# A change to a kernel

A Trainium2 kernel in Tile for eight cores. Each change is traced through the code before it is run; then its result is given, and at the end why.

## The inputs

From the reference program:

~~~python
D_MODEL = 2048
BATCH = 1
SEQ = 512
DEPTH = 1
MIX_WIDTH = D_MODEL
ATTN_WIDTH = MIX_WIDTH // 2
CONV_WIDTH = MIX_WIDTH - ATTN_WIDTH
N_HEADS = 8
HEAD_DIM = ATTN_WIDTH // N_HEADS
QK_DIM = HEAD_DIM // 2
CONV_K = 3
D_FF = ((8 * D_MODEL + 3 * 256 - 1) // (3 * 256)) * 256
N_BUCKETS = 32
MAX_DISTANCE = 128
Q_BLOCK = 128
NORM_EPS = 1e-6
SUBLN_EPS = 1e-5
IN_COLS = 3 * ATTN_WIDTH + 3 * CONV_WIDTH
kernel_name = "hybrid_diffattn_shortconv_sandwich"
_drawn_inputs = setup_float32
def setup_float32(seed: int = 0) -> dict:
    key = jax.random.key(0)
    ks = jax.random.split(key, 20)
    f32 = jnp.float32
    nrm = lambda k, shape, s: jax.random.normal(k, shape, f32) * s
    gain = lambda k, shape: 1.0 + 0.05 * jax.random.normal(k, shape, f32)
    return {
        "x": jax.random.normal(ks[0], (BATCH, SEQ, D_MODEL), f32),
        "w_in": nrm(ks[1], (DEPTH, D_MODEL, IN_COLS), D_MODEL ** -0.5),
        "w_out": nrm(ks[2], (DEPTH, MIX_WIDTH, D_MODEL), MIX_WIDTH ** -0.5),
        "lambda_q1": nrm(ks[3], (DEPTH, QK_DIM), 0.1),
        "lambda_k1": nrm(ks[4], (DEPTH, QK_DIM), 0.1),
        "lambda_q2": nrm(ks[5], (DEPTH, QK_DIM), 0.1),
        "lambda_k2": nrm(ks[6], (DEPTH, QK_DIM), 0.1),
        "subln_gain": gain(ks[7], (DEPTH, HEAD_DIM)),
        "conv_w": nrm(ks[8], (DEPTH, CONV_K, CONV_WIDTH), CONV_K ** -0.5),
        "conv_norm_gain": gain(ks[9], (DEPTH, CONV_WIDTH)),
        "rel_bias": nrm(ks[10], (N_BUCKETS, N_HEADS), 0.5),
        "w_gate": nrm(ks[11], (DEPTH, D_MODEL, D_FF), D_MODEL ** -0.5),
        "w_up": nrm(ks[12], (DEPTH, D_MODEL, D_FF), D_MODEL ** -0.5),
        "w_down": nrm(ks[13], (DEPTH, D_FF, D_MODEL), D_FF ** -0.5),
        "norm_mix_pre": gain(ks[14], (DEPTH, D_MODEL)),
        "norm_mix_post": gain(ks[15], (DEPTH, D_MODEL)),
        "norm_ffn_pre": gain(ks[16], (DEPTH, D_MODEL)),
        "norm_ffn_post": gain(ks[17], (DEPTH, D_MODEL)),
    }
def setup_float32(seed=0):
    import zlib
    import numpy as np
    out = dict(_drawn_inputs(seed))
    spreads = {}
    factors = {'lambda_q1': 3.938, 'lambda_k1': 2.858, 'lambda_q2': 8.0}
    for name, (base, spread) in spreads.items():
        noise = np.random.default_rng([zlib.crc32(name.encode()), seed]).standard_normal(out[name].shape)
        drawn = base * np.exp(spread * noise) if base else spread * noise
        out[name] = __import__('jax').numpy.asarray(drawn.astype(out[name].dtype))
    for name, factor in factors.items():
        out[name] = (out[name] * factor).astype(out[name].dtype)
    return out
def setup_inputs():
    return {k: jnp.asarray(v).astype(jnp.bfloat16) for k, v in setup_float32(0).items()}
~~~

## The kernel

This version passes the check below.

~~~python
import math
import numpy as np
import ml_dtypes
import concourse.bass as bass
from concourse import mybir
BF = mybir.dt.bfloat16
F32 = mybir.dt.float32
ALU = mybir.AluOpType
ACT = mybir.ActivationFunctionType
AX = mybir.AxisListType
NOSYNC = mybir.DependencyInfo(mybir.DependencyClass.NoSync, mybir.DependencyReason.DATA)
SYNC = mybir.DependencyInfo(mybir.DependencyClass.Sync, mybir.DependencyReason.DATA)
GROUPS = [list(range(8))]
ALL = ("core_a", "core_b", "hbm")
D = 2048
S = 512
P = 128
KT = D // P
FF = 704
NEG = -1e30
def input_shard_spec():
    return {
        "w_gate": (None, None, ALL),
        "w_up": (None, None, ALL),
        "w_down": (None, ALL, None),
        "conv_w": (None, None, ALL),
        "conv_norm_gain": (None, ALL),
    }
def _bucket(n):
    n = max(n, 0)
    if n < 16:
        return n
    v = np.float32(np.log(np.float32(n) / np.float32(16.0))) / np.float32(math.log(8.0)) * np.float32(16.0)
    return min(16 + int(v), 31)
def kernel(tc, ins, outs):
    nc = tc.nc
    out = outs[0]
    ident_np = np.eye(P, dtype=np.float32)
    anti_np = ident_np[::-1].copy()
    sel_np = np.zeros((P, 2, 32), np.float32)
    for r in range(8):
        for a in range(16):
            for h in range(2):
                sel_np[r * 16 + a, h, h * 16 + a] = 1.0
    cb_np = np.concatenate([anti_np, sel_np.reshape(P, 64), np.ones((P, P), np.float32)], axis=1)
    bsel_np = np.zeros((P, P), np.float32)
    for i in range(P):
        for j in range(P):
            if i % 16 == j % 16:
                bsel_np[i, j] = 1.0
    oh_np = np.zeros((33, 384), np.float32)
    for m in range(384):
        dist = 255 - m
        if dist >= 0:
            oh_np[_bucket(dist), m] = 1.0
        else:
            oh_np[32, m] = 1.0
    id_d = nc.inline_tensor(ident_np.astype(ml_dtypes.bfloat16), name="idf")
    cb_d = nc.inline_tensor(cb_np.astype(ml_dtypes.bfloat16), name="cbf")
    bsel_d = nc.inline_tensor(bsel_np, name="bsel")
    oh_d = nc.inline_tensor(oh_np.astype(ml_dtypes.bfloat16), name="onehot")
    bias_d = nc.dram_tensor("bias_scratch", [1, 384], BF)
    x, w_in, w_out = ins["x"], ins["w_in"], ins["w_out"]
    import contextlib
    with contextlib.ExitStack() as st:
        cp = st.enter_context(tc.sbuf_pool(name="cp", bufs=1))
        wk = st.enter_context(tc.sbuf_pool(name="wk", bufs=2))
        ps = st.enter_context(tc.psum_pool(name="ps", bufs=4))
        def bank(name, dtype=F32):
            return ps.tile([P, 512 if dtype == F32 else 1024], dtype, name=name, tag="ps", bufs=4)
        def acc(name):
            return ps.tile([P, 512], F32, name=name, tag="acc", bufs=4)
        chain = []
        def wload(dst, src, depth=2):
            d = nc.sync.dma_start(out=dst, in_=src)
            if len(chain) >= depth:
                tc.add_manual_dep(d.ins, chain[-depth].ins.name, SYNC, reason="bound the loads in flight")
            chain.append(d)
        def gain(nm):
            g = cp.tile([P, 256], BF, name="g_" + nm)
            src = ins[nm][0, :].rearrange("(q o f) -> q o f", q=8, o=1)
            nc.sync.dma_start(out=g[:], in_=src.broadcast_to([8, 16, 256]))
            return g
        nc.scalar.preload_act_table_set("natural_log_exp_and_others")
        ident = cp.tile([P, P], BF, name="ident")
        nc.sync.dma_start(out=ident[:], in_=id_d[:])
        ident = ident[:]
        g16 = cp.tile([KT, P], BF, name="g16")
        nc.scalar.dma_start(out=g16[:], in_=ins["norm_mix_pre"][0, :].rearrange("(k p) -> k p", p=P))
        xn = cp.tile([P, 4, D], BF, name="xn", tag="rs")
        def load_x(t, c0=0, c1=D):
            if t < 2:
                nc.sync.dma_start(out=xn[:, t, c0:c1], in_=x[0, t * P:(t + 1) * P, c0:c1])
            else:
                wload(xn[:, t, c0:c1], x[0, t * P:(t + 1) * P, c0:c1])
        load_x(0, 0, 1024)
        load_x(0, 1024, D)
        load_x(1)
        spid = nc.sync.partition_id()
        gpid = nc.gpsimd.partition_id()
        cb = cp.tile([P, 320], BF, name="cb")
        nc.scalar.dma_start(out=cb[:], in_=cb_d[:])
        anti, sel, ones = cb[:, 0:128], cb[:, 128:192], cb[:, 192:320]
        wi = cp.tile([P, 6, KT, 128], BF, name="wi", tag="big")
        def load_wi(i, k0, k1):
            src = w_in[0, k0 * P:k1 * P, bass.ds(spid * 128 + 1024 * i, 128)]
            wload(wi[:, i, k0:k1, :], src.rearrange("(k p) f -> p k f", p=P))
        for k0 in (0, 8):
            for i in (0, 1, 2):
                load_wi(i, k0, k0 + 8)
        load_x(2)
        load_x(3)
        for k0 in (0, 8):
            for i in (4, 5, 3):
                load_wi(i, k0, k0 + 8)
        oh = cp.tile([33, 384], BF, name="oh")
        nc.scalar.dma_start(out=oh[:], in_=oh_d[:])
        rb = cp.tile([33, 1], BF, name="rb")
        nc.vector.memset(rb[:], NEG)
        nc.gpsimd.dma_start(out=rb[0:32, :], in_=ins["rel_bias"][:, bass.ds(gpid, 1)])
        lamt = cp.tile([P, 4, 64], BF, name="lamt")
        for i, nm in enumerate(("lambda_q1", "lambda_k1", "lambda_q2", "lambda_k2")):
            nc.gpsimd.dma_start(out=lamt[:, i, :], in_=ins[nm].broadcast_to([P, 64]))
        cw = cp.tile([P, 3], BF, name="cw")
        nc.gpsimd.dma_start(out=cw[:], in_=ins["conv_w"][0].rearrange("k c -> c k"))
        cg = cp.tile([P, 1], BF, name="cg")
        nc.gpsimd.dma_start(out=cg[:], in_=ins["conv_norm_gain"].rearrange("o c -> c o"))
        sg = cp.tile([P, 1], BF, name="sg")
        nc.gpsimd.dma_start(out=sg[:], in_=ins["subln_gain"].rearrange("o c -> c o"))
        xt = cp.tile([P, 4, 256], BF, name="xt")
        for t in range(4):
            src = x[0, bass.ds(spid * 16 + t * 128, 16), :]
            nc.sync.dma_start(out=xt[:, t, :], in_=src.rearrange("a (q f) -> q a f", q=8))
        bsel = cp.tile([P, P], F32, name="bsel")
        nc.sync.dma_start(out=bsel[:], in_=bsel_d[:])
        wo = cp.tile([P, 2, D], BF, name="wo")
        for i in range(2):
            wload(wo[:, i, :], w_out[0, bass.ds(spid * 128 + 1024 * i, 128), :])
        g_mix_post = gain("norm_mix_post")
        g_ffn_pre = gain("norm_ffn_pre")
        g_ffn_post = gain("norm_ffn_post")
        wg = cp.tile([P, KT, FF], BF, name="wg")
        wu = cp.tile([P, KT, FF], BF, name="wu")
        for c0, c1 in ((0, 256), (256, 512), (512, 704)):
            for k0 in range(0, KT, 8):
                for w_sb, nm in ((wg, "w_gate"), (wu, "w_up")):
                    src = ins[nm][0, k0 * P:(k0 + 8) * P, c0:c1]
                    wload(w_sb[:, k0:k0 + 8, c0:c1], src.rearrange("(k p) f -> p k f", p=P))
        warm = cp.tile([P, 512], BF, name="warm")
        nc.vector.memset(warm[:], 0.0)
        onesf = cp.tile([P, P], F32, name="onesf")
        nc.vector.memset(onesf[:], 1.0)
        nhalf = cp.tile([P, 1], F32, name="nhalf")
        nc.vector.memset(nhalf[:], -0.5)
        eps6 = cp.tile([P, 1], F32, name="eps6")
        nc.vector.memset(eps6[:], 1e-6)
        eps5 = cp.tile([P, 1], F32, name="eps5")
        nc.vector.memset(eps5[:], 1e-5)
        def rstd_act(ssq, n, eps, w=1, name="r"):
            ln = wk.tile([P, w], F32, name=name + "ln", bufs=2)
            nc.scalar.activation(ln[:], ssq, ACT.Ln, scale=1.0 / n, bias=eps[:, 0:1])
            r = wk.tile([P, w], F32, name=name + "rs", bufs=2)
            nc.scalar.activation(r[:], ln[:], ACT.Exp, scale=-0.5)
            return r
        def rstd_pow(ssq, n, eps, name="r"):
            ms = wk.tile([P, 1], F32, name=name + "ms", bufs=2)
            nc.vector.tensor_scalar(ms[:], ssq, 1.0 / n, eps, op0=ALU.mult, op1=ALU.add)
            r = wk.tile([P, 1], F32, name=name + "rs", bufs=2)
            nc.gpsimd.tensor_tensor(r[:], ms[:], nhalf[:], op=ALU.pow)
            return r
        def row_ssq(src, name):
            junk = wk.tile([P, 256], BF, name="junk", bufs=2)
            ss = wk.tile([P, 1], F32, name=name + "ss", bufs=2)
            nc.scalar.activation(junk[:], src, ACT.Square, accum_out=ss[:])
            pb = bank(name + "pb")
            nc.tensor.matmul(pb[:, 0:1], lhsT=bsel[:], rhs=ss[:], start=True, stop=True)
            return pb[:, 0:1]
        def send(cc, sem, dst, src, **pat):
            inc = cc.remote_dma_broadcast_einops(dst, src, remote_sem=sem, **pat)
            cc.wait_inc(sem, inc, acquire=[dst])
            return cc.last_trigger
        def sum_rows(rs, name):
            po = bank(name + "po")
            for h in range(2):
                for s in range(4):
                    q = 2 * s + h
                    nc.tensor.matmul(po[32 * s:32 * s + 32, 0:256], lhsT=sel[:, h * 32:(h + 1) * 32],
                                     rhs=rs[:, q * 256:(q + 1) * 256], start=(h == 0), stop=(h == 1),
                                     tile_position=(0, 32 * s), skip_group_check=True)
            return po
        hx = cp.tile([P, KT, S], BF, name="hx", tag="hx")
        h2 = cp.tile([P, 4, 8, 256], BF, name="h2")
        cr = cp.tile([8, S], F32, name="cr")
        bias_ps = bank("biasps")
        c0t = cp.tile([1, 1], F32, name="c0t")
        crow = cp.tile([1, 384], BF, name="crow")
        hank = cp.tile([P, 256], BF, name="hank")
        nlam = cp.tile([P, 1], F32, name="nlam")
        sg8 = cp.tile([P, 1], F32, name="sg8")
        cwf = cp.tile([P, 3], F32, name="cwf")
        cgf = cp.tile([P, 1], F32, name="cgf")
        def bias_table():
            nc.tensor.matmul(bias_ps[0:1, 0:384], lhsT=rb[:], rhs=oh[:], start=True, stop=True)
            nc.vector.tensor_copy(c0t[:], bias_ps[0:1, 0:1])
            nc.vector.tensor_scalar(crow[:], bias_ps[0:1, 0:384], c0t[:, 0:1], None, op0=ALU.subtract)
            src = crow[0:1, 0:384]
            src = bass.AP(src.tensor, src.offset, [src.ap[0], [1, P], [1, 256]])
            nc.gpsimd.dma_start(out=hank[:], in_=src)
        def small_values(after):
            lp = cp.tile([P, 2, 64], F32, name="lp")
            first = nc.vector.tensor_tensor(lp[:, 0, :], lamt[:, 0, :], lamt[:, 1, :], op=ALU.mult)
            nc.vector.tensor_tensor(lp[:, 1, :], lamt[:, 2, :], lamt[:, 3, :], op=ALU.mult)
            later(first, after)
            ls = cp.tile([P, 2], F32, name="ls")
            nc.vector.tensor_reduce(ls[:], lp[:], axis=AX.X, op=ALU.add)
            le = cp.tile([P, 2], F32, name="le")
            nc.scalar.activation(le[:], ls[:], ACT.Exp)
            nc.vector.scalar_tensor_tensor(nlam[:], le[:, 1:2], -0.2, le[:, 0:1], op0=ALU.add, op1=ALU.subtract)
            for i_ in (nc.vector.tensor_scalar(sg8[:], sg[:], 0.8, None, op0=ALU.mult),
                       nc.vector.tensor_copy(cwf[:], cw[:]), nc.vector.tensor_copy(cgf[:], cg[:])):
                later(i_, first)
        gT = cp.tile([P, KT], F32, name="gT")
        ss0 = cp.tile([P, 4], F32, name="ss0")
        ss4 = cp.tile([P, 2, 4], F32, name="ss4")
        R = cp.tile([P, S], F32, name="R")
        R2 = cp.tile([P, S], F32, name="R2")
        def xpose(t):
            ts_ = slice(t * P, (t + 1) * P)
            for k0, k1 in ((0, 5), (5, 10), (10, 16)):
                n = (k1 - k0) * P
                pt = bank("xpt", BF)
                for k in range(k0, k1):
                    nc.tensor.transpose(pt[:, (k - k0) * P:(k - k0 + 1) * P], xn[:, t, k * P:(k + 1) * P], ident)
                if k0 == 10:
                    for k in range(k0, k1):
                        last = nc.scalar.activation(hx[:, k, ts_], pt[:, (k - k0) * P:(k - k0 + 1) * P], ACT.Copy, scale=gT[:, k:k + 1])
                else:
                    nc.vector.tensor_tensor(hx[:, k0:k1, ts_], pt[:, 0:n].rearrange("p (k f) -> p k f", f=P),
                                            gT[:, k0:k1].rearrange("p (k o) -> p k o", o=1).broadcast_to([P, k1 - k0, P]), op=ALU.mult)
            return last
        def later(ins_, after):
            tc.add_manual_dep(ins_.ins, after.ins.name, NOSYNC, reason="keep the order")
        def xstat_task(t):
            for j in range(4):
                junk = wk.tile([P, 512], BF, name="xjunk2", bufs=2)
                nc.scalar.activation(junk[:], xn[:, t, j * 512:(j + 1) * 512], ACT.Square, accum_out=ss4[:, t - 2, j:j + 1])
                yield 1.2
            nc.vector.tensor_reduce(ss0[:, t:t + 1], ss4[:, t - 2, :], axis=AX.X, op=ALU.add)
            mark(("ss", t), 0.3)
            yield 0.3
        def xrms_task():
            yield has(("ss", 2), ("ss", 3))
            xrms(1)
        def xstat(t, after):
            junk = wk.tile([P, D], BF, name="xjunk", tag="mp", bufs=2)
            sq = nc.scalar.activation(junk[:], xn[:, t, :], ACT.Square, accum_out=ss0[:, t:t + 1])
            later(sq, after)
        def xrms(g):
            sl = slice(g * 256, g * 256 + 256)
            dgs = wk.tile([P, 256], F32, name="dgs", bufs=1)
            for i in range(2):
                last = nc.vector.tensor_scalar(dgs[:, i * P:(i + 1) * P], ident, ss0[:, 2 * g + i:2 * g + i + 1], None, op0=ALU.mult)
            pr = bank("xr")
            nc.tensor.matmul(pr[:, 0:256], lhsT=onesf[:], rhs=dgs[:], start=True, stop=True)
            ln = wk.tile([P, 256], F32, name="xln", bufs=1)
            nc.scalar.activation(ln[:], pr[:, 0:256], ACT.Ln, scale=1.0 / D, bias=eps6[:, 0:1])
            nc.scalar.activation(R[:, sl], ln[:], ACT.Exp, scale=-0.5)
            nc.scalar.activation(R2[:, sl], ln[:], ACT.Exp, scale=-1.0)
            return last
        def mov(h, t0, nt, kt):
            q, b = divmod(kt, 2)
            off = b * 128 + q * 16
            if h is hx:
                return h[:, kt, t0 * P:(t0 + nt) * P]
            return h[:, t0:t0 + nt, :, off:off + 16]
        qT = cp.tile([P, S], BF, name="qT")
        kT = cp.tile([P, S], BF, name="kT")
        v = cp.tile([P, 4, P], BF, name="v")
        u = cp.tile([P, 2 + S], F32, name="u")
        nc.vector.memset(u[:, 0:2], 0.0)
        aT = cp.tile([P, 4, P], BF, name="aT")
        cT = cp.tile([P, 4, P], BF, name="cT")
        class Plan:
            def __init__(self):
                self.now, self.side, self.n = 0.0, [], 0
            def add(self, gen, delay=0.0):
                self.side.append([self.now + delay, self.n, gen])
                self.n += 1
            def step(self, e):
                before = self.now
                try:
                    d = next(e[2])
                    if callable(d):
                        e[0] = d
                    else:
                        e[0] = self.now + d
                except StopIteration:
                    self.side.remove(e)
            def ready(self, e):
                return e[0]() if callable(e[0]) else e[0] <= self.now
            def run_ready(self):
                while True:
                    r = [e for e in self.side if self.ready(e)]
                    if not r:
                        return
                    self.step(min(r, key=lambda e: e[1]))
            def dense(self, fn, cost):
                self.run_ready()
                fn()
                self.now += cost
            def until(self, cond):
                self.run_ready()
                while not cond():
                    times = [e[0] for e in self.side if not callable(e[0])]
                    assert times, "nothing left to wait for"
                    self.now = max(self.now, min(times))
                    self.run_ready()
        plan = Plan()
        done = {}
        def has(*keys):
            return lambda: all(done.get(k, 1e9) <= plan.now for k in keys)
        def mark(key, delay=0.0):
            done[key] = plan.now + delay
        def wake(delay):
            def g():
                yield delay
            plan.add(g())
        COL = 1 / 1950.0
        def mm_units(units, n):
            for u in units:
                plan.dense(u, n * COL)
        def pieces(p_of, ws, t0, nt, kn):
            n = nt * P
            def unit(i, p_, k0):
                for kt in range(k0, k0 + kn):
                    nc.tensor.matmul(p_, lhsT=wi[:, i, kt, :], rhs=mov(hx, t0, nt, kt), start=(kt == 0 and i not in (1, 5)), stop=(kt == KT - 1), skip_group_check=True)
            for k0 in range(0, KT, 8):
                for i in ws:
                    for k in range(k0, k0 + 8, kn):
                        yield lambda i=i, k=k: unit(i, p_of[i], k)
        def proj_qkv(t0, nt, kn=8):
            n = nt * P
            sl = slice(t0 * P, t0 * P + n)
            qk, pv = acc("pqk"), acc("pv")
            p_of = {0: qk[:, 0:n], 1: qk[:, 256:256 + n], 2: pv[:, 0:n]}
            for fn in pieces(p_of, (0, 1, 2), t0, nt, kn):
                yield fn, kn * n * COL
            nc.vector.scalar_tensor_tensor(qT[:, sl], p_of[0], 0.125, R[:, sl], op0=ALU.mult, op1=ALU.mult)
            nc.vector.tensor_tensor(kT[:, sl], p_of[1], R[:, sl], op=ALU.mult)
            vT = wk.tile([P, 256], BF, name="vT", bufs=2)
            nc.vector.tensor_tensor(vT[:, 0:n], p_of[2], R[:, sl], op=ALU.mult)
            def vtask():
                yield 1.2
                pt = bank("vpt", BF)
                for i in range(nt):
                    nc.tensor.transpose(pt[:, i * P:(i + 1) * P], vT[:, i * P:(i + 1) * P], ident)
                nc.vector.tensor_copy(v[:, t0:t0 + nt, :], pt[:, 0:n])
                mark(("qkv", t0 // 2))
            plan.add(vtask())
        def proj_conv(t0, nt, kn=8):
            n = nt * P
            g = t0 // 2
            o = t0 * P
            sl = slice(o, o + n)
            ch, pg = acc("pch"), acc("pgb")
            p_of = {4: ch[:, 0:n], 5: ch[:, 256:256 + n], 3: pg[:, 0:n]}
            for j, fn in enumerate(pieces(p_of, (4, 5, 3), t0, nt, kn)):
                if j == 5 * 8 // kn:
                    gc = wk.tile([P, 256], F32, name="gc", bufs=2)
                    nc.vector.tensor_tensor(gc[:, 0:n], p_of[4], R2[:, sl], op=ALU.mult)
                    nc.vector.tensor_tensor(u[:, 2 + o:2 + o + n], p_of[5], gc[:, 0:n], op=ALU.mult)
                    y = wk.tile([P, 256], F32, name="y", bufs=2)
                    nc.vector.tensor_scalar(y[:, 0:n], u[:, 2 + o:2 + o + n], cwf[:, 2:3], None, op0=ALU.mult)
                    nc.vector.scalar_tensor_tensor(y[:, 0:n], u[:, 1 + o:1 + o + n], cwf[:, 1:2], y[:, 0:n], op0=ALU.mult, op1=ALU.add)
                    nc.vector.scalar_tensor_tensor(y[:, 0:n], u[:, o:o + n], cwf[:, 0:1], y[:, 0:n], op0=ALU.mult, op1=ALU.add)
                    nc.gpsimd.tensor_tensor(y[:, 0:n], y[:, 0:n], R[:, sl], op=ALU.mult)
                yield fn, kn * n * COL
            c = wk.tile([P, 256], F32, name="c", bufs=2)
            nc.vector.tensor_tensor(c[:, 0:n], p_of[3], y[:, 0:n], op=ALU.mult)
            c2 = wk.tile([P, 256], BF, name="c2", bufs=2)
            nc.scalar.activation(c2[:, 0:n], c[:, 0:n], ACT.Square)
            def task():
                yield 1.3
                pss = bank("pss")
                nc.tensor.matmul(pss[0:1, 0:n], lhsT=ones[:, 0:1], rhs=c2[:, 0:n], start=True, stop=True)
                css = wk.tile([1, 256], F32, name="css", bufs=2)
                nc.scalar.copy(css[:, 0:n], pss[0:1, 0:n])
                send(c1, sem_c[g], cr[:, o:o + n], css[:, 0:n], repeat="R p f -> S (R p) f")
                yield 2.6
                pr = bank("pr")
                nc.tensor.matmul(pr[:, 0:n], lhsT=onesf[0:8, :], rhs=cr[:, o:o + n], start=True, stop=True)
                rr = rstd_act(pr[:, 0:n], 1024, eps6, w=256, name="c")
                nc.vector.scalar_tensor_tensor(cT[:, t0:t0 + nt, :].rearrange("p t f -> p (t f)"), c[:, 0:n], cgf[:, 0:1], rr[:, 0:n], op0=ALU.mult, op1=ALU.mult)
                mark(("c", g), 2.0)
                yield 2.0
            plan.add(task())
        def attention(t):
            yield has(("qkv", t // 2))
            nk = (t + 1) * P
            qs = slice(t * P, (t + 1) * P)
            lo = max(t - 1, 0) * P
            bw = nk - lo
            s_ = [bank("s0"), bank("s1")]
            for c in range(2):
                cs = slice(64 * c, 64 * c + 64)
                nc.tensor.matmul(s_[c][:, 0:nk], lhsT=qT[cs, qs], rhs=kT[cs, 0:nk], start=True, stop=False, skip_group_check=True)
            for c in range(2):
                nc.tensor.matmul(s_[c][:, lo:nk], lhsT=anti, rhs=hank[:, 256 - bw:256], start=False, stop=True, skip_group_check=True)
            nm = wk.tile([P, 2], F32, name="nm", bufs=3)
            sm = wk.tile([P, 2], F32, name="sm", bufs=3)
            pe = wk.tile([P, 2, 512], BF, name="pe", bufs=2)
            for c in range(2):
                nc.vector.tensor_reduce(nm[:, c:c + 1], s_[c][:, 0:nk], axis=AX.X, op=ALU.max, negate=True)
                nc.scalar.activation(pe[:, c, 0:nk], s_[c][:, 0:nk], ACT.Exp, bias=nm[:, c:c + 1], accum_out=sm[:, c:c + 1])
            r = wk.tile([P, 2], F32, name="rcp", bufs=3)
            nc.vector.reciprocal(r[:], sm[:])
            f1 = wk.tile([P, 1], F32, name="f1", bufs=3)
            nc.vector.scalar_tensor_tensor(f1[:], nlam[:], sm[:, 0:1], r[:, 1:2], op0=ALU.mult, op1=ALU.mult)
            dg = wk.tile([P, P], BF, name="dg", bufs=2)
            nc.vector.tensor_scalar(dg[:], ident, f1[:, 0:1], None, op0=ALU.mult)
            yield 2.6 + 2.2 * nk / 1000
            pw = bank("pw")
            for kt in range(t + 1):
                ks = slice(kt * P, (kt + 1) * P)
                nc.tensor.matmul(pw[:, ks], lhsT=pe[:, 0, ks], rhs=ident, start=True, stop=False)
                nc.tensor.matmul(pw[:, ks], lhsT=pe[:, 1, ks], rhs=dg[:], start=False, stop=True)
            wT = wk.tile([P, 512], BF, name="wT", bufs=2)
            nc.scalar.copy(wT[:, 0:nk], pw[:, 0:nk])
            yield 0.6 + nk / 1200
            po = bank("po")
            for kt in range(t + 1):
                nc.tensor.matmul(po[:, 0:P], lhsT=wT[:, kt * P:(kt + 1) * P], rhs=v[:, kt, :], start=(kt == 0), stop=(kt == t))
            o = wk.tile([P, P], F32, name="o", bufs=2)
            nc.vector.tensor_scalar(o[:], po[:, 0:P], r[:, 0:1], None, op0=ALU.mult)
            junk = wk.tile([P, P], BF, name="junka", bufs=2)
            ss = wk.tile([P, 1], F32, name="ass", bufs=3)
            nc.scalar.activation(junk[:], o[:], ACT.Square, accum_out=ss[:])
            rr = rstd_act(ss[:], P, eps5, name="a")
            ob = wk.tile([P, P], BF, name="ob", bufs=2)
            nc.vector.tensor_scalar(ob[:], o[:], rr[:, 0:1], None, op0=ALU.mult)
            yield 2.6
            pt = bank("apt", BF)
            nc.tensor.transpose(pt[:, 0:P], ob[:], ident)
            nc.scalar.activation(aT[:, t, :], pt[:, 0:P], ACT.Copy, scale=sg8[:, 0:1])
            mark(("a", t), 0.6)
            yield 0.6
        x1 = cp.tile([P, 4, 256], F32, name="x1")
        def row_post(po, g, base, dst, name):
            junk = wk.tile([P, 256], BF, name="junk", bufs=2)
            ss = wk.tile([P, 1], F32, name=name + "ss", bufs=2)
            nc.scalar.activation(junk[:], po, ACT.Square, accum_out=ss[:])
            yield 0.8
            pb = bank(name + "pb")
            nc.tensor.matmul(pb[:, 0:1], lhsT=bsel[:], rhs=ss[:], start=True, stop=True)
            r = rstd_pow(pb[:, 0:1], D, 1e-6, name=name)
            tmp = wk.tile([P, 256], F32, name="tmp", bufs=2)
            nc.vector.scalar_tensor_tensor(tmp[:], po, r[:, 0:1], g[:], op0=ALU.mult, op1=ALU.mult)
            nc.vector.tensor_tensor(dst, tmp[:], base, op=ALU.add)
        def mix(t):
            yield has(("a", t), ("c", t // 2))
            mp = wk.tile([P, D], BF, name="mp", tag="mp", bufs=2)
            pm = []
            for n in range(4):
                pm.append(bank("pm"))
                for i, l in ((0, aT), (1, cT)):
                    nc.tensor.matmul(pm[n][:], lhsT=l[:, t, :], rhs=wo[:, i, n * 512:(n + 1) * 512], start=(i == 0), stop=(i == 1))
                eng = nc.vector.tensor_copy if n % 2 else nc.scalar.copy
                eng(mp[:, n * 512:(n + 1) * 512], pm[n][:])
            plan.now += 8 * 512 * COL
            send(c1, sem_m[t], rs[:, t, :], mp[:], rearrange="R (S a) f -> S (R a) f")
            yield 4.2
            po = sum_rows(rs[:, t, :], "m")
            plan.now += 0.3
            yield 0.0
            yield from row_post(po[:, 0:256], g_mix_post, xt[:, t, :], x1[:, t, :], "nm_")
            junk = wk.tile([P, 256], BF, name="junk", bufs=2)
            ss = wk.tile([P, 1], F32, name="n2ss", bufs=2)
            nc.scalar.activation(junk[:], x1[:, t, :], ACT.Square, accum_out=ss[:])
            yield 3.2
            pb = bank("n2pb")
            nc.tensor.matmul(pb[:, 0:1], lhsT=bsel[:], rhs=ss[:], start=True, stop=True)
            r = rstd_pow(pb[:, 0:1], D, 1e-6, name="n2_")
            hn = wk.tile([P, 256], BF, name="hn", bufs=2)
            nc.vector.scalar_tensor_tensor(hn[:], x1[:, t, :], r[:, 0:1], g_ffn_pre[:], op0=ALU.mult, op1=ALU.mult)
            yield 2.2
            pt = bank("n2pt", BF)
            for b in range(2):
                nc.tensor.transpose(pt[:, b * P:(b + 1) * P], hn[:, b * P:(b + 1) * P], ident)
            hT = wk.tile([P, 256], BF, name="hT", bufs=4)
            nc.vector.tensor_copy(hT[:], pt[:, 0:256])
            send(c1, sem_h[t], h2[:, t], hT[:], repeat="R p f -> S p R f")
            mark(("h2", t), 3.2)
            yield 3.2
        hf = cp.tile([P, 6, S], BF, name="hf")
        def ffn_up(t0, nt):
            n = nt * P
            sl = slice(t0 * P, t0 * P + n)
            def unit(m, p_, w_sb, kts):
                ms = slice(m * P, (m + 1) * P)
                for kt in kts:
                    nc.tensor.matmul(p_[:, 0:n], lhsT=w_sb[:, kt, ms], rhs=mov(h2, t0, nt, kt), start=(kt == 0), stop=(kt == KT - 1))
            for m in range(5):
                pg, pu = acc("pg"), acc("pu")
                for w_sb, p_ in ((wg, pg), (wu, pu)):
                    for k0 in range(0, KT, 4):
                        plan.dense(lambda: unit(m, p_, w_sb, range(k0, k0 + 4)), 4 * n * COL)
                sv = wk.tile([P, 256], BF, name="sv", bufs=3)
                nc.scalar.activation(sv[:, 0:n], pg[:, 0:n], ACT.Silu)
                nc.vector.tensor_tensor(hf[:, m, sl], pu[:, 0:n], sv[:, 0:n], op=ALU.mult)
            pg, pu = acc("pg"), acc("pu")
            def unit2(kts):
                for kt in kts:
                    nc.tensor.matmul(pg[0:64, 0:n], lhsT=wg[:, kt, 640:704], rhs=mov(h2, t0, nt, kt), start=(kt == 0), stop=(kt == KT - 1), tile_position=(0, 0), skip_group_check=True)
                    nc.tensor.matmul(pu[64:128, 0:n], lhsT=wu[:, kt, 640:704], rhs=mov(h2, t0, nt, kt), start=(kt == 0), stop=(kt == KT - 1), tile_position=(0, 64), skip_group_check=True)
            plan.dense(lambda: unit2(range(KT)), 16 * n * COL)
            sv = wk.tile([P, 256], BF, name="sv", bufs=3)
            nc.scalar.activation(sv[64:128, 0:n], pg[0:64, 0:n], ACT.Silu)
            nc.vector.tensor_tensor(hf[0:64, 5, sl], pu[64:128, 0:n], sv[64:128, 0:n], op=ALU.mult)
            nc.vector.tensor_tensor(hf[64:128, 5, sl], pu[64:128, 0:n], sv[64:128, 0:n], op=ALU.mult)
        def down(t):
            ts_ = slice(t * P, (t + 1) * P)
            fp = wk.tile([P, D], BF, name="fp", tag="mp", bufs=2)
            pd = [acc("pd") for _ in range(4)]
            def full(n):
                for k in range(5):
                    nc.tensor.matmul(pd[n][:], lhsT=hf[:, k, ts_], rhs=wd[:, k, n * 512:(n + 1) * 512], start=(k == 0), stop=False, skip_group_check=True)
            def half(n):
                for m in (n, n + 2):
                    hs = slice(0, 64) if m < 2 else slice(64, 128)
                    nc.tensor.matmul(pd[m][:], lhsT=hf[hs, 5, ts_], rhs=wdl[hs, n * 512:(n + 1) * 512], start=False, stop=True, skip_group_check=True)
            for n in (0, 2, 1, 3):
                plan.dense(lambda: full(n), 5 * 512 * COL)
                if n >= 2:
                    plan.dense(lambda: half(n - 2), 512 * COL)
                    for m, eng in ((n - 2, nc.scalar.copy), (n, nc.vector.tensor_copy)):
                        eng(fp[:, m * 512:(m + 1) * 512], pd[m][:])
            send(c2, sem_f[t], rs2[:, t, :], fp[:], rearrange="R (S a) f -> S (R a) f")
            plan.add(down_post(t))
        def down_post(t):
            yield 4.2
            po = sum_rows(rs2[:, t, :], "f")
            plan.now += 0.3
            ob = wk.tile([P, 256], BF, name="outb", bufs=2)
            yield from row_post(po[:, 0:256], g_ffn_post, x1[:, t, :], ob[:], "nf_")
            send(c2, sem_o[t], ev[:, t], ob[:], repeat="R (q a) f -> S (R a) (q f)", sizes={"q": 8})
            nc.sync.dma_start(out=out[0, t * P:(t + 1) * P, :], in_=ev[:, t])
        order = st.enter_context(tc.manual_schedule(engines={mybir.EngineType.PE}))
        pw_ = bank("warm")
        for _ in range(7):
            nc.tensor.matmul(pw_[:], lhsT=warm[:, 0:P], rhs=warm[:], start=True, stop=True)
        gps = bank("gps", BF)
        nc.tensor.transpose(gps[:, 0:KT], g16[:], ident[0:KT, 0:KT])
        nc.vector.tensor_copy(gT[:], gps[:, 0:KT])
        xpose(0)
        last = xpose(1)
        bias_table()
        xstat(0, last)
        xstat(1, last)
        plan.now = 7.0
        for j, (fn, cost) in enumerate(proj_qkv(0, 2)):
            plan.now = max(plan.now, 6.6 + 1.456 * j)
            if j == 3:
                last = xrms(0)
                small_values(last)
            plan.dense(fn, cost)
        plan.add(attention(0))
        plan.add(attention(1))
        plan.until(lambda: plan.now > 16.0)
        xpose(2)
        xpose(3)
        plan.now += 2.1
        plan.add(xstat_task(2))
        plan.add(xstat_task(3))
        plan.add(xrms_task())
        rs = cp.tile([P, 4, D], BF, name="rs", tag="rs")
        cc1 = tc.collective(replica_groups=GROUPS, shared_outs=[rs[:], h2[:], cr[:]], sems=10)
        c1 = cc1.__enter__()
        sem_c, sem_m, sem_h = c1.sems[0:2], c1.sems[2:6], c1.sems[6:10]
        conv0, qkv1 = proj_conv(0, 2), proj_qkv(2, 2, kn=4)
        j, left = 0, True
        while j < 6 or left:
            if j < 6 and (plan.now >= 18.0 + 1.456 * j or not left):
                fn, cost = next(conv0)
                j += 1
            else:
                nx = next(qkv1, None)
                if nx is None:
                    left = False
                    continue
                fn, cost = nx
            plan.dense(fn, cost)
            if j == 6:
                j = 7
                assert next(conv0, None) is None
        plan.add(mix(0))
        plan.add(mix(1))
        plan.add(attention(2))
        plan.add(attention(3))
        for fn, cost in proj_conv(2, 2, kn=4):
            plan.dense(fn, cost)
        plan.add(mix(2))
        plan.add(mix(3))
        plan.until(has(("h2", 0), ("h2", 1)))
        ffn_up(0, 2)
        plan.until(has(("h2", 2), ("h2", 3)))
        cc1.__exit__(None, None, None)
        wda = cp.tile([P, 5 * D + 1024], BF, name="wda", tag="big")
        wd = wda[:, 0:5 * D].rearrange("p (k f) -> p k f", k=5)
        wdl = wda[:, 5 * D:]
        wload(wdl[0:64, :], ins["w_down"][0, 640:704, 0:1024])
        wload(wdl[64:128, :], ins["w_down"][0, 640:704, 1024:2048])
        for k in range(5):
            wload(wd[:, k, :], ins["w_down"][0, k * P:(k + 1) * P, :])
        rs2 = rs
        ev = cp.tile([P, 4, D], BF, name="ev", tag="hx")
        cc2 = tc.collective(replica_groups=GROUPS, shared_outs=[rs2[:], ev[:]], sems=8)
        c2 = cc2.__enter__()
        sem_f, sem_o = c2.sems[0:4], c2.sems[4:8]
        down(0)
        down(1)
        ffn_up(2, 2)
        down(2)
        down(3)
        plan.until(lambda: not plan.side)
        cc2.__exit__(None, None, None)
~~~

## The check

Each version is built for the chip and then run in the instruction-level simulator with its race detector on. The run must end, and the outputs must be finite and agree with the reference within bounds. A version can fail by a data race, a semaphore race, a deadlock, NaN or inf, wrong values, a read of memory that it has not written, or a refusal by the build. The simulator fills memory that was never written with NaN and refuses most reads of bytes that still belong to an earlier tile. Tile gives a tile its slot at its first write; tiles of one tag take their slots in the order in which the code first writes them, while other ready work may be reordered; a deadlock over slots is found when the kernel is built.

## Change 1, to the kernel above

~~~diff
--- before.py
+++ after.py
@@ -110,8 +110,8 @@
                 load_wi(i, k0, k0 + 8)
         load_x(2)
         load_x(3)
-        for k0 in (0, 8):
-            for i in (4, 5, 3):
+        for i in (4, 5, 3):
+            for k0 in (0, 8):
                 load_wi(i, k0, k0 + 8)
         oh = cp.tile([33, 384], BF, name="oh")
         nc.scalar.dma_start(out=oh[:], in_=oh_d[:])
@@ -141,11 +141,12 @@
         g_ffn_post = gain("norm_ffn_post")
         wg = cp.tile([P, KT, FF], BF, name="wg")
         wu = cp.tile([P, KT, FF], BF, name="wu")
-        for c0, c1 in ((0, 256), (256, 512), (512, 704)):
-            for k0 in range(0, KT, 8):
+        for c0, c1 in ((0, 384), (384, 704)):
+            held = len(chain)
+            for k0 in range(0, KT, 4):
                 for w_sb, nm in ((wg, "w_gate"), (wu, "w_up")):
-                    src = ins[nm][0, k0 * P:(k0 + 8) * P, c0:c1]
-                    wload(w_sb[:, k0:k0 + 8, c0:c1], src.rearrange("(k p) f -> p k f", p=P))
+                    src = ins[nm][0, k0 * P:(k0 + 4) * P, c0:c1]
+                    wload(w_sb[:, k0:k0 + 4, c0:c1], src.rearrange("(k p) f -> p k f", p=P))
         warm = cp.tile([P, 512], BF, name="warm")
         nc.vector.memset(warm[:], 0.0)
         onesf = cp.tile([P, P], F32, name="onesf")
@@ -251,6 +252,7 @@
         def xrms_task():
             yield has(("ss", 2), ("ss", 3))
             xrms(1)
+            mark("xr")
         def xstat(t, after):
             junk = wk.tile([P, D], BF, name="xjunk", tag="mp", bufs=2)
             sq = nc.scalar.activation(junk[:], xn[:, t, :], ACT.Square, accum_out=ss0[:, t:t + 1])
@@ -329,11 +331,11 @@
         def mm_units(units, n):
             for u in units:
                 plan.dense(u, n * COL)
-        def pieces(p_of, ws, t0, nt, kn):
+        def pieces(p_of, ws, t0, nt, kn, share=()):
             n = nt * P
             def unit(i, p_, k0):
                 for kt in range(k0, k0 + kn):
-                    nc.tensor.matmul(p_, lhsT=wi[:, i, kt, :], rhs=mov(hx, t0, nt, kt), start=(kt == 0 and i not in (1, 5)), stop=(kt == KT - 1), skip_group_check=True)
+                    nc.tensor.matmul(p_, lhsT=wi[:, i, kt, :], rhs=mov(hx, t0, nt, kt), start=(kt == 0 and i not in share), stop=(kt == KT - 1), skip_group_check=True)
             for k0 in range(0, KT, 8):
                 for i in ws:
                     for k in range(k0, k0 + 8, kn):
@@ -343,7 +345,7 @@
             sl = slice(t0 * P, t0 * P + n)
             qk, pv = acc("pqk"), acc("pv")
             p_of = {0: qk[:, 0:n], 1: qk[:, 256:256 + n], 2: pv[:, 0:n]}
-            for fn in pieces(p_of, (0, 1, 2), t0, nt, kn):
+            for fn in pieces(p_of, (0, 1, 2), t0, nt, kn, share=(1,)):
                 yield fn, kn * n * COL
             nc.vector.scalar_tensor_tensor(qT[:, sl], p_of[0], 0.125, R[:, sl], op0=ALU.mult, op1=ALU.mult)
             nc.vector.tensor_tensor(kT[:, sl], p_of[1], R[:, sl], op=ALU.mult)
@@ -357,42 +359,43 @@
                 nc.vector.tensor_copy(v[:, t0:t0 + nt, :], pt[:, 0:n])
                 mark(("qkv", t0 // 2))
             plan.add(vtask())
-        def proj_conv(t0, nt, kn=8):
-            n = nt * P
-            g = t0 // 2
-            o = t0 * P
-            sl = slice(o, o + n)
-            ch, pg = acc("pch"), acc("pgb")
-            p_of = {4: ch[:, 0:n], 5: ch[:, 256:256 + n], 3: pg[:, 0:n]}
-            for j, fn in enumerate(pieces(p_of, (4, 5, 3), t0, nt, kn)):
-                if j == 5 * 8 // kn:
-                    gc = wk.tile([P, 256], F32, name="gc", bufs=2)
-                    nc.vector.tensor_tensor(gc[:, 0:n], p_of[4], R2[:, sl], op=ALU.mult)
-                    nc.vector.tensor_tensor(u[:, 2 + o:2 + o + n], p_of[5], gc[:, 0:n], op=ALU.mult)
-                    y = wk.tile([P, 256], F32, name="y", bufs=2)
-                    nc.vector.tensor_scalar(y[:, 0:n], u[:, 2 + o:2 + o + n], cwf[:, 2:3], None, op0=ALU.mult)
-                    nc.vector.scalar_tensor_tensor(y[:, 0:n], u[:, 1 + o:1 + o + n], cwf[:, 1:2], y[:, 0:n], op0=ALU.mult, op1=ALU.add)
-                    nc.vector.scalar_tensor_tensor(y[:, 0:n], u[:, o:o + n], cwf[:, 0:1], y[:, 0:n], op0=ALU.mult, op1=ALU.add)
-                    nc.gpsimd.tensor_tensor(y[:, 0:n], y[:, 0:n], R[:, sl], op=ALU.mult)
-                yield fn, kn * n * COL
-            c = wk.tile([P, 256], F32, name="c", bufs=2)
-            nc.vector.tensor_tensor(c[:, 0:n], p_of[3], y[:, 0:n], op=ALU.mult)
-            c2 = wk.tile([P, 256], BF, name="c2", bufs=2)
-            nc.scalar.activation(c2[:, 0:n], c[:, 0:n], ACT.Square)
+        def proj_conv():
+            pc, ph, pg = acc("pgc"), acc("phc"), acc("pgb")
+            p_of = {4: pc[:], 5: ph[:], 3: pg[:]}
+            gc = wk.tile([P, S], F32, name="gc", bufs=1)
+            y = wk.tile([P, S], F32, name="y", bufs=1)
+            for i in (4, 5, 3):
+                for j, fn in enumerate(pieces(p_of, (i,), 0, 4, 4)):
+                    yield fn, 4 * S * COL
+                    if i == 5 and j == 1:
+                        plan.until(has("xr"))
+                        nc.vector.tensor_tensor(gc[:], pc[:], R2[:], op=ALU.mult)
+                if i == 5:
+                    nc.vector.tensor_tensor(u[:, 2:], ph[:], gc[:], op=ALU.mult)
+                    nc.vector.tensor_scalar(y[:], u[:, 2:], cwf[:, 2:3], None, op0=ALU.mult)
+                    nc.vector.scalar_tensor_tensor(y[:], u[:, 1:1 + S], cwf[:, 1:2], y[:], op0=ALU.mult, op1=ALU.add)
+                    nc.vector.scalar_tensor_tensor(y[:], u[:, 0:S], cwf[:, 0:1], y[:], op0=ALU.mult, op1=ALU.add)
+                    nc.vector.tensor_tensor(y[:], y[:], R[:], op=ALU.mult)
+            c = wk.tile([P, S], F32, name="c", bufs=1)
+            nc.vector.tensor_tensor(c[:], pg[:], y[:], op=ALU.mult)
+            c2 = wk.tile([P, S], BF, name="c2", bufs=1)
+            nc.scalar.activation(c2[:], c[:], ACT.Square)
             def task():
-                yield 1.3
+                yield 1.6
                 pss = bank("pss")
-                nc.tensor.matmul(pss[0:1, 0:n], lhsT=ones[:, 0:1], rhs=c2[:, 0:n], start=True, stop=True)
-                css = wk.tile([1, 256], F32, name="css", bufs=2)
-                nc.scalar.copy(css[:, 0:n], pss[0:1, 0:n])
-                send(c1, sem_c[g], cr[:, o:o + n], css[:, 0:n], repeat="R p f -> S (R p) f")
-                yield 2.6
+                nc.tensor.matmul(pss[0:1, :], lhsT=ones[:, 0:1], rhs=c2[:], start=True, stop=True)
+                css = wk.tile([1, S], F32, name="css", bufs=1)
+                nc.scalar.copy(css[:], pss[0:1, :])
+                send(c1, sem_c, cr[:], css[:], repeat="R p f -> S (R p) f")
+                yield 3.4
                 pr = bank("pr")
-                nc.tensor.matmul(pr[:, 0:n], lhsT=onesf[0:8, :], rhs=cr[:, o:o + n], start=True, stop=True)
-                rr = rstd_act(pr[:, 0:n], 1024, eps6, w=256, name="c")
-                nc.vector.scalar_tensor_tensor(cT[:, t0:t0 + nt, :].rearrange("p t f -> p (t f)"), c[:, 0:n], cgf[:, 0:1], rr[:, 0:n], op0=ALU.mult, op1=ALU.mult)
-                mark(("c", g), 2.0)
-                yield 2.0
+                nc.tensor.matmul(pr[:], lhsT=onesf[0:8, :], rhs=cr[:], start=True, stop=True)
+                for g in range(2):
+                    sl = slice(256 * g, 256 * g + 256)
+                    rr = rstd_act(pr[:, sl], 1024, eps6, w=256, name="c")
+                    nc.vector.scalar_tensor_tensor(cT[:, 2 * g:2 * g + 2, :].rearrange("p t f -> p (t f)"), c[:, sl], cgf[:, 0:1], rr[:], op0=ALU.mult, op1=ALU.mult)
+                    mark(("c", g), 2.2 + g)
+                yield 2.2
             plan.add(task())
         def attention(t):
             yield has(("qkv", t // 2))
@@ -445,17 +448,18 @@
             mark(("a", t), 0.6)
             yield 0.6
         x1 = cp.tile([P, 4, 256], F32, name="x1")
+        xss = cp.tile([P, 4], F32, name="xss")
         def row_post(po, g, base, dst, name):
+            mg = wk.tile([P, 256], F32, name="tmp", bufs=2)
+            ss = wk.tile([P, 1], F32, name=name + "ss", bufs=2)
             junk = wk.tile([P, 256], BF, name="junk", bufs=2)
-            ss = wk.tile([P, 1], F32, name=name + "ss", bufs=2)
             nc.scalar.activation(junk[:], po, ACT.Square, accum_out=ss[:])
+            nc.vector.tensor_tensor(mg[:], po, g[:], op=ALU.mult)
             yield 0.8
             pb = bank(name + "pb")
             nc.tensor.matmul(pb[:, 0:1], lhsT=bsel[:], rhs=ss[:], start=True, stop=True)
             r = rstd_pow(pb[:, 0:1], D, 1e-6, name=name)
-            tmp = wk.tile([P, 256], F32, name="tmp", bufs=2)
-            nc.vector.scalar_tensor_tensor(tmp[:], po, r[:, 0:1], g[:], op0=ALU.mult, op1=ALU.mult)
-            nc.vector.tensor_tensor(dst, tmp[:], base, op=ALU.add)
+            nc.vector.scalar_tensor_tensor(dst, mg[:], r[:, 0:1], base, op0=ALU.mult, op1=ALU.add)
         def mix(t):
             yield has(("a", t), ("c", t // 2))
             mp = wk.tile([P, D], BF, name="mp", tag="mp", bufs=2)
@@ -468,26 +472,40 @@
                 eng(mp[:, n * 512:(n + 1) * 512], pm[n][:])
             plan.now += 8 * 512 * COL
             send(c1, sem_m[t], rs[:, t, :], mp[:], rearrange="R (S a) f -> S (R a) f")
+            st_ = wk.tile([P, 4], F32, name="mst", bufs=2)
+            junk = wk.tile([P, 256], BF, name="junk", bufs=2)
+            nc.scalar.activation(junk[:], xt[:, t, :], ACT.Square, accum_out=st_[:, 3:4])
             yield 4.2
-            po = sum_rows(rs[:, t, :], "m")
+            po = sum_rows(rs[:, t, :], "m")[:, 0:256]
             plan.now += 0.3
-            yield 0.0
-            yield from row_post(po[:, 0:256], g_mix_post, xt[:, t, :], x1[:, t, :], "nm_")
+            mg = wk.tile([P, 256], F32, name="tmp", bufs=2)
             junk = wk.tile([P, 256], BF, name="junk", bufs=2)
-            ss = wk.tile([P, 1], F32, name="n2ss", bufs=2)
-            nc.scalar.activation(junk[:], x1[:, t, :], ACT.Square, accum_out=ss[:])
+            nc.scalar.activation(junk[:], po, ACT.Square, accum_out=st_[:, 0:1])
+            nc.vector.tensor_tensor(mg[:], po, g_mix_post[:], op=ALU.mult)
+            junk = wk.tile([P, 256], BF, name="junk", bufs=2)
+            nc.scalar.activation(junk[:], mg[:], ACT.Square, accum_out=st_[:, 2:3])
+            junk = wk.tile([P, 256], F32, name="junkv", bufs=2)
+            nc.vector.tensor_tensor_reduce(junk[:], xt[:, t, :], mg[:], 2.0, 0.0, ALU.mult, ALU.add, st_[:, 1:2])
+            yield 1.6
+            pb = bank("n2pb")
+            nc.tensor.matmul(pb[:, 0:4], lhsT=bsel[:], rhs=st_[:], start=True, stop=True)
+            r1 = rstd_pow(pb[:, 0:1], D, 1e-6, name="n1_")
+            nc.vector.scalar_tensor_tensor(x1[:, t, :], mg[:], r1[:, 0:1], xt[:, t, :], op0=ALU.mult, op1=ALU.add)
+            q1 = wk.tile([P, 1], F32, name="q1", bufs=2)
+            nc.vector.scalar_tensor_tensor(q1[:], r1[:], pb[:, 2:3], pb[:, 1:2], op0=ALU.mult, op1=ALU.add)
+            q2 = wk.tile([P, 1], F32, name="q2", bufs=2)
+            nc.vector.scalar_tensor_tensor(q2[:], r1[:], q1[:, 0:1], pb[:, 3:4], op0=ALU.mult, op1=ALU.add)
+            r2 = rstd_pow(q2[:], D, 1e-6, name="n2_")
+            hn = wk.tile([P, 256], BF, name="hn", bufs=2)
+            nc.vector.scalar_tensor_tensor(hn[:], x1[:, t, :], r2[:, 0:1], g_ffn_pre[:], op0=ALU.mult, op1=ALU.mult)
             yield 3.2
-            pb = bank("n2pb")
-            nc.tensor.matmul(pb[:, 0:1], lhsT=bsel[:], rhs=ss[:], start=True, stop=True)
-            r = rstd_pow(pb[:, 0:1], D, 1e-6, name="n2_")
-            hn = wk.tile([P, 256], BF, name="hn", bufs=2)
-            nc.vector.scalar_tensor_tensor(hn[:], x1[:, t, :], r[:, 0:1], g_ffn_pre[:], op0=ALU.mult, op1=ALU.mult)
-            yield 2.2
             pt = bank("n2pt", BF)
             for b in range(2):
                 nc.tensor.transpose(pt[:, b * P:(b + 1) * P], hn[:, b * P:(b + 1) * P], ident)
             hT = wk.tile([P, 256], BF, name="hT", bufs=4)
-            nc.vector.tensor_copy(hT[:], pt[:, 0:256])
+            cpy = nc.vector.tensor_copy(hT[:], pt[:, 0:256])
+            if t == 1:
+                tc.add_manual_dep(chain[held].ins, cpy.ins.name, SYNC, reason="the gather goes first")
             send(c1, sem_h[t], h2[:, t], hT[:], repeat="R p f -> S p R f")
             mark(("h2", t), 3.2)
             yield 3.2
@@ -573,33 +591,20 @@
         plan.add(xstat_task(3))
         plan.add(xrms_task())
         rs = cp.tile([P, 4, D], BF, name="rs", tag="rs")
-        cc1 = tc.collective(replica_groups=GROUPS, shared_outs=[rs[:], h2[:], cr[:]], sems=10)
+        cc1 = tc.collective(replica_groups=GROUPS, shared_outs=[rs[:], h2[:], cr[:]], sems=9)
         c1 = cc1.__enter__()
-        sem_c, sem_m, sem_h = c1.sems[0:2], c1.sems[2:6], c1.sems[6:10]
-        conv0, qkv1 = proj_conv(0, 2), proj_qkv(2, 2, kn=4)
-        j, left = 0, True
-        while j < 6 or left:
-            if j < 6 and (plan.now >= 18.0 + 1.456 * j or not left):
-                fn, cost = next(conv0)
-                j += 1
-            else:
-                nx = next(qkv1, None)
-                if nx is None:
-                    left = False
-                    continue
-                fn, cost = nx
+        sem_c, sem_m, sem_h = c1.sems[0], c1.sems[1:5], c1.sems[5:9]
+        for j, (fn, cost) in enumerate(proj_conv()):
+            if j % 2 == 0:
+                plan.run_ready()
+                plan.now = max(plan.now, 20.2 + 1.456 * (j // 2))
             plan.dense(fn, cost)
-            if j == 6:
-                j = 7
-                assert next(conv0, None) is None
-        plan.add(mix(0))
-        plan.add(mix(1))
+        for t in range(4):
+            plan.add(mix(t))
+        for fn, cost in proj_qkv(2, 2, kn=4):
+            plan.dense(fn, cost)
         plan.add(attention(2))
         plan.add(attention(3))
-        for fn, cost in proj_conv(2, 2, kn=4):
-            plan.dense(fn, cost)
-        plan.add(mix(2))
-        plan.add(mix(3))
         plan.until(has(("h2", 0), ("h2", 1)))
         ffn_up(0, 2)
         plan.until(has(("h2", 2), ("h2", 3)))
~~~

### Trace

1. The diff, hunk by hunk.
 - `w_in` loads for i in 4, 5, 3: loop nest swapped.
 - `wg`/`wu` loads: two column groups (0:384, 384:704), four-row-tile pieces, and a new `held`.
 - `mark("xr")` after `xrms(1)`.
 - `pieces` gains `share`; `proj_qkv` passes `share=(1,)`.
 - `proj_conv` becomes one 512-column pass with three `acc` banks, one-buffer `gc`, `y`, `c`, `c2`, `css`, and one `cr` send.
 - `xss` tile added; `row_post` writes `mg` (tag `tmp`) before the `bsel` matmul.
 - `mix` forms four sums in `st_` and one `bsel` matmul, then `q1`, `q2`, `r2`; a manual dependency is added at t == 1.
 - Collective 1: 9 semaphores. Driver loop rewritten.

2. Weight coverage. Per group k0 = 0, 4, 8, 12 for `wg` and `wu`, so 8 loads. Rows reach 16 tiles; columns 0:384 and 384:704 make 704. The last `held` is the index of the first `wg` load of 384:704. The `wi` swap still covers k0 = 0 and 8 for each i.

3. The manual dependency: does it close a cycle? In `wload`, `add_manual_dep(d.ins, chain[-depth].ins.name, SYNC...)` makes the first argument wait for the second. So `chain[held]` waits for the `hT` copy of t = 1. With depth 2, `chain[held+2]`, `held+4` and so on wait behind it; `held+1` waits only for `held-1`. Columns from 384 are read by `ffn_up` m = 3, 4 and `unit2`. `ffn_up(0, 2)` is emitted after `plan.until(has(("h2", 0), ("h2", 1)))`, so on PE it follows everything the copy needs. The copy depends on `wo`, `xt`, gains and `wi`, all loaded at lower chain indices or outside the chain. `wda` loads come later still. No data cycle forms.

4. The same edge points from an early instruction to a later one. Could the sync queue block on it? Scheduling happens when the context closes, over ready work, so the held load can be placed after other sync work. It is not the first write of `wg`, so no slot order is tied to it. Whether the builder accepts such an edge is not printed; nothing printed refuses it.

5. Convolution banks. `acc` has 4 slots: `pqk`, `pv`, then `pgc`, `phc`, `pgb`, then the second `pqk`, `pv`. First writes follow i = 4, 5, 3, the code order. The third conv bank needs the first `pqk` freed by the `qT`/`kT` products, whose `R` comes from `xrms(0)`, emitted at j == 3. The second pair needs the conv banks or the first `pv`, freed by vector reads. Each conv output fills 512 fp32, one bank, and `start` at kt 0 clears only that bank. In `proj_qkv`, i = 0 clears the shared bank first and i = 1 then overwrites columns 256:512 whose bits are clear, as the Trainium skill's PSUM page states.

6. Is `R2[:]` written before `gc`? `pieces(..., 4)` gives four units per i. After unit j = 1 of i = 5, `plan.until(has("xr"))` runs. The two statistics tasks take four 1.2 steps, then `mark(("ss", t), 0.3)` with an equal `yield 0.3`; the numeric entries bring `now` to that mark. `xrms_task` then writes columns 256:512 of `R` and `R2`, before `gc` is emitted. Columns 0:256 came from `xrms(0)`.

7. Taps. `u` has 514 columns; `u[:, 2:]`, `u[:, 1:1 + S]`, `u[:, 0:S]` are 512 wide, and columns 0:2 are zeroed. `hx` for four row tiles comes from `xpose(0..3)`, emitted earlier.

8. Semaphores. `sem_c` is now `c1.sems[0]`, used by one send; `[1:5]` and `[5:9]` give four each: 9. `css` [1, 512] from 8 ranks fills `cr` [8, 512]. The Plan waits stay live: `("c", 0)` is marked 2.2 ahead with an equal yield, and `("c", 1)` at 3.2 is covered by `mix(0)` and attention steps.

9. Mix arithmetic. Column 0 = Σpo², 1 = 2Σxt·mg, 2 = Σmg², 3 = Σxt². `q1 = r1*pb2 + pb1`; `q2 = r1*q1 + pb3`. This equals Σ(xt + r1·mg)². All four columns are written before the matmul reads `st_[:]`.

10. Operands. In `q1`, `pb[:, 1:2]` is a PSUM tensor while `pb[:, 2:3]` is a pointer scalar; the Trainium skill's PSUM page allows one PSUM tensor input and does not count pointer scalars. `q2` has one. GpSimd `pow` sees SBUF only. The Square on ScalarE and the product on VectorE read one `po` bank; Tile serializes same-bank pairs within a tensor. `tensor_tensor_reduce` takes SBUF operands; its signature is not printed.

11. Slots: could `mst` (2 buffers) and `junk` deadlock? A third `st_` waits for the first mix's pb matmul. If `mix(2)` were emitted before `mix(0)`'s second part, its `junk` would precede the junk tiles `mix(0)` needs, and a cycle would close. Taking conv's end as 0: task 1.6 + 3.4 + 2.2 puts `mix(0)` at 7.2; it adds 2.1, and `mix(1)` another 2.1, to 11.4. Lower task numbers run first, so `vtask` runs at 11.4 and `attention(2)` starts there. Its delays 3.4, 0.9, 2.6, 0.6 reach about 18.9. `mix(0)` resumes at 13.5 and `mix(1)` at about 15.6, both before `mix(2)`. The `tmp` tag likewise holds at most two live tiles. The cycle does not form.

12. Space. Conv buffers keep their totals (2 × 256 becomes 1 × 512). New: `junkv` 2048, `mst`, `q1`, `q2` 192, net over all small tiles, these included, about 64. Persistent tiles sum to 161,024 bytes with `xss`; work tiles: 11,264 (junk, xjunk2, mp) + 3,072 + 9,216 conv + 4,096 + 480 + 4,096 + 4,736 attention + 4,096 (tmp, junkv) + 640 small + 5,632 (hn, hT, sv, outb) = 47,328. The total, 208,352, is under about 212,800 by about 4,500.

13. Row post. `mg` is read after one matmul wait of 0.8; the down tasks are spaced by several units, so two `tmp` slots serve. `po` is released sooner than before. `xss` is never accessed, so no read of it can fail.

14. Weighing. No certain fault was found. The riskiest new access is the held `wg` load depending on a later copy; `plan.until(has(("h2", 0), ("h2", 1)))` before `ffn_up(0, 2)` closes it. The remaining doubts are the builder's handling of that edge and the new reduce instruction. The forecast is a pass.

Verdict before the run: it passes the check (chance of passing: 76 in 100).

### Result

The version passed the check.

## Why change 1 passed

A near version read memory that it had not written, or went out of bounds:

~~~text
concourse.bass_interp.WorkerFailure: Worker process crashed during simulation: 1 (exit code 1), 2 (exit code 1), 3 (exit code 1), 4 (exit code 1), 5 (exit code 1), 6 (exit code 1), 7 (exit code 1), 8 (exit code 1)
Worker 1 raised RuntimeError: Attempt to read data for sbuf tensor R2_208 (id: 44) accessed memory that's partially uninitialized
(The other workers' errors are in this exception's `raised`, and on stderr.)
~~~

From that version to this one:

~~~diff
--- before.py
+++ after.py
@@ -253,4 +253,5 @@
             yield has(("ss", 2), ("ss", 3))
             xrms(1)
+            mark("xr")
         def xstat(t, after):
             junk = wk.tile([P, D], BF, name="xjunk", tag="mp", bufs=2)
@@ -365,9 +366,10 @@
             y = wk.tile([P, S], F32, name="y", bufs=1)
             for i in (4, 5, 3):
-                for fn in pieces(p_of, (i,), 0, 4, 4):
+                for j, fn in enumerate(pieces(p_of, (i,), 0, 4, 4)):
                     yield fn, 4 * S * COL
-                if i == 4:
-                    nc.vector.tensor_tensor(gc[:], pc[:], R2[:], op=ALU.mult)
-                elif i == 5:
+                    if i == 5 and j == 1:
+                        plan.until(has("xr"))
+                        nc.vector.tensor_tensor(gc[:], pc[:], R2[:], op=ALU.mult)
+                if i == 5:
                     nc.vector.tensor_tensor(u[:, 2:], ph[:], gc[:], op=ALU.mult)
                     nc.vector.tensor_scalar(y[:], u[:, 2:], cwf[:, 2:3], None, op0=ALU.mult)
~~~

The place most easily broken is the read of all 512 columns of `R2` in `gc`. Columns 0:256 come from `xrms(0)`, emitted at `j == 3` of the first `proj_qkv`. Columns 256:512 come from `xrms(1)`, which runs only inside `xrms_task`, when the plan reaches it. Tile derives dependencies from the code's order, so a read emitted before its writer has nothing to wait for.

Two lines keep the order: `mark("xr")` directly after `xrms(1)`, and `plan.until(has("xr"))` directly before `nc.vector.tensor_tensor(gc[:], pc[:], R2[:], op=ALU.mult)`. `until` steps the side tasks until the mark exists, so the writer is emitted first. The later `y` product with `R[:]` is covered too, since `xrms(1)` writes both.

The near version had neither line. It emitted the read as soon as the four units of i = 4 had been issued, at a time set by the plan's cost numbers alone. Its message, a read of `R2_208` "partially uninitialized", fits exactly this: the first half written, the second not. In the earlier kernel `proj_conv(0, 2)` read only columns 0:256 of `R2`, and the second half was read in `proj_conv(2, 2, kn=4)`, which was emitted only after all the units of `proj_qkv(2, 2, kn=4)`.

On a chip. No chip run of this version is shown, and a pass in the simulator leaves that open.

The trace in hindsight. Step 6 decided it: it names `plan.until(has("xr"))` and the writers of both halves of `R2`. Step 14 ranks the held load as the riskiest access instead, and the near version's run points to `R2`. The pass settles, for the checker, the doubts about the builder accepting the edge from `chain[held]` to the later copy and about the `tensor_tensor_reduce` signature; both rested on unprinted builder behaviour. Step 11's times are wrong, because `dense` runs side tasks only between its units. The conv task's steps fall at about 2.1 and 5.8 after conv's end, so `("c", 0)` comes due at about 8.0. `vtask` and the first step of `attention(2)` run at about 7.5, before `mix(0)`. By the same cost numbers `mix(2)` starts at about 16.3, just before `mix(1)` would resume, so "both before `mix(2)`" is false. `mix(0)`'s pb matmul, for which the third `st_` waits, is emitted at about 16.2 and still precedes `mix(2)`; the pass shows that no slot deadlock was found. Step 12's total was not reprinted by any run; the pass shows only that the kernel fits.

To carry over. When a change widens a read to a whole tile whose halves are written by separately scheduled tasks, check that the code emits the last writer before the read through an explicit condition, and not through estimated times.
